# Moving the conditioning vector, conv scratch and running square sum of the first phases from SBUF to PSUM

A Trainium2 kernel in raw Bass, reviewed for correctness before it was run.

## The reference

~~~python
import jax, jax.numpy as jnp
from jax import lax
import numpy as np
D_MODEL = 1024
BATCH = 1
SEQ = 256
DEPTH = 2
N_MIXERS = 2
CONV_WIDTH = 3
MLA_HEADS = 8
Q_LORA = 384
KV_LORA = 256
QK_NOPE = 128
QK_ROPE = 64
QK_HEAD = QK_NOPE + QK_ROPE
V_HEAD = 128
ROPE_THETA = 10000.0
ATTN_BLOCK = 128
PEER_HEADS = 8
PEER_KEYS = 128
PEER_EXPERTS = PEER_KEYS * PEER_KEYS
PEER_DKEY = 256
PEER_HALF = PEER_DKEY // 2
PEER_TOPK = 16
PEER_CHUNK = 128
NORM_EPS = 1e-6
kernel_name = "hybrid_shortconv_mla_peer_adaln"
def rms_norm(x, g):
    xf = x.astype(jnp.float32)
    y = xf * lax.rsqrt(jnp.mean(xf * xf, axis=-1, keepdims=True) + NORM_EPS)
    return (y * g.astype(jnp.float32)).astype(x.dtype)
def modulate(x, g, shift, scale):
    return rms_norm(x, g) * (1 + scale[:, None, :]) + shift[:, None, :]
def short_conv_mixer(h, w_in, w_conv, w_out):
    b_gate, c_gate, v = jnp.split(h @ w_in, 3, axis=-1)
    u = c_gate * v
    conv = lax.conv_general_dilated(
        u, w_conv[:, None, :].astype(u.dtype), window_strides=(1,),
        padding=[(CONV_WIDTH - 1, 0)], dimension_numbers=("NWC", "WIO", "NWC"),
        feature_group_count=D_MODEL)
    return (b_gate * conv) @ w_out
def apply_rope(x, cos, sin):
    half = x.shape[-1] // 2
    x1, x2 = x[..., :half], x[..., half:]
    return jnp.concatenate([x1 * cos - x2 * sin, x1 * sin + x2 * cos], axis=-1)
def mla_mixer(h, positions, w_in, q_a_g, kv_a_g, w_qb, w_kvb, q_g, k_g, w_out):
    B, S, _ = h.shape
    q_lat, kv_lat, k_rope = jnp.split(h @ w_in, [Q_LORA, Q_LORA + KV_LORA], axis=-1)
    q = (rms_norm(q_lat, q_a_g) @ w_qb).reshape(B, S, MLA_HEADS, QK_HEAD)
    kv = (rms_norm(kv_lat, kv_a_g) @ w_kvb).reshape(B, S, MLA_HEADS, QK_NOPE + V_HEAD)
    k_nope, v = kv[..., :QK_NOPE], kv[..., QK_NOPE:]
    k = jnp.concatenate(
        [k_nope, jnp.broadcast_to(k_rope[:, :, None, :], (B, S, MLA_HEADS, QK_ROPE))], axis=-1)
    q = rms_norm(q, q_g)
    k = rms_norm(k, k_g)
    inv_freq = ROPE_THETA ** (-jnp.arange(0, QK_ROPE, 2, dtype=jnp.float32) / QK_ROPE)
    ang = positions[..., None].astype(jnp.float32) * inv_freq
    cos = jnp.cos(ang)[:, :, None, :].astype(h.dtype)
    sin = jnp.sin(ang)[:, :, None, :].astype(h.dtype)
    q = jnp.concatenate([q[..., :QK_NOPE], apply_rope(q[..., QK_NOPE:], cos, sin)], axis=-1)
    k = jnp.concatenate([k[..., :QK_NOPE], apply_rope(k[..., QK_NOPE:], cos, sin)], axis=-1)
    scale = QK_HEAD ** -0.5
    outs = []
    for start in range(0, S, ATTN_BLOCK):
        end = start + ATTN_BLOCK
        s = jnp.einsum("bqhd,bkhd->bhqk", q[:, start:end], k[:, :end]).astype(jnp.float32) * scale
        mask = (start + jnp.arange(ATTN_BLOCK))[:, None] >= jnp.arange(end)[None, :]
        p = jax.nn.softmax(jnp.where(mask, s, -jnp.inf), axis=-1).astype(v.dtype)
        outs.append(jnp.einsum("bhqk,bkhd->bqhd", p, v[:, :end]))
    o = jnp.concatenate(outs, axis=1).reshape(B, S, MLA_HEADS * V_HEAD)
    return o @ w_out
def peer_mixer(h, w_q, subkeys, u_tab, v_tab):
    B, S, D = h.shape
    tokens = h.reshape(-1, PEER_CHUNK, D)
    def chunk_fn(xc):
        C = xc.shape[0]
        q = (xc @ w_q).reshape(C, PEER_HEADS, 2, PEER_HALF)
        s = jnp.einsum("chpd,hpnd->chpn", q, subkeys).astype(jnp.float32)
        top_s, top_i = lax.top_k(s, PEER_TOPK)
        cand = top_s[:, :, 0, :, None] + top_s[:, :, 1, None, :]
        best_s, best_pos = lax.top_k(cand.reshape(C, PEER_HEADS, PEER_TOPK * PEER_TOPK), PEER_TOPK)
        ia = jnp.take_along_axis(top_i[:, :, 0], best_pos // PEER_TOPK, axis=-1)
        ib = jnp.take_along_axis(top_i[:, :, 1], best_pos % PEER_TOPK, axis=-1)
        expert = ia * PEER_KEYS + ib
        g = jax.nn.softmax(best_s, axis=-1).astype(xc.dtype)
        act = jax.nn.gelu(jnp.einsum("chkd,cd->chk", u_tab[expert], xc), approximate=False) * g
        return jnp.einsum("chk,chkd->cd", act, v_tab[expert])
    return lax.map(chunk_fn, tokens).reshape(B, S, D)
def setup_inputs(seed: int = 0) -> dict:
    key = jax.random.key(seed)
    ks = jax.random.split(key, 24)
    f32 = jnp.float32
    n_conv = (DEPTH + N_MIXERS - 1) // N_MIXERS
    n_mla = DEPTH // N_MIXERS
    D = D_MODEL
    def nrm(k, shape, std):
        return jax.random.normal(k, shape, f32) * std
    def gain(k, shape):
        return 1.0 + 0.02 * jax.random.normal(k, shape, f32)
    x = jax.random.normal(ks[0], (BATCH, SEQ, D), f32)
    c = jax.random.normal(ks[1], (BATCH, D), f32)
    positions = jnp.broadcast_to(jnp.arange(SEQ, dtype=jnp.int32)[None, :], (BATCH, SEQ))
    return {
        "x": x,
        "c": c,
        "positions": positions,
        "tok_norm": gain(ks[2], (DEPTH, D)),
        "ch_norm": gain(ks[3], (DEPTH, D)),
        "ada_w": nrm(ks[4], (DEPTH, D, 6 * D), 0.5 * D ** -0.5),
        "ada_b": nrm(ks[5], (DEPTH, 6 * D), 0.02),
        "conv_in_w": nrm(ks[6], (n_conv, D, 3 * D), D ** -0.5),
        "conv_w": nrm(ks[7], (n_conv, CONV_WIDTH, D), CONV_WIDTH ** -0.5),
        "conv_out_w": nrm(ks[8], (n_conv, D, D), D ** -0.5),
        "mla_in_w": nrm(ks[9], (n_mla, D, Q_LORA + KV_LORA + QK_ROPE), D ** -0.5),
        "q_a_norm": gain(ks[10], (n_mla, Q_LORA)),
        "kv_a_norm": gain(ks[11], (n_mla, KV_LORA)),
        "q_b_w": nrm(ks[12], (n_mla, Q_LORA, MLA_HEADS * QK_HEAD), Q_LORA ** -0.5),
        "kv_b_w": nrm(ks[13], (n_mla, KV_LORA, MLA_HEADS * (QK_NOPE + V_HEAD)), KV_LORA ** -0.5),
        "q_norm": gain(ks[14], (n_mla, QK_HEAD)),
        "k_norm": gain(ks[15], (n_mla, QK_HEAD)),
        "mla_out_w": nrm(ks[16], (n_mla, MLA_HEADS * V_HEAD, D), (MLA_HEADS * V_HEAD) ** -0.5),
        "peer_q_w": nrm(ks[17], (DEPTH, D, PEER_HEADS * PEER_DKEY), D ** -0.5),
        "peer_subkeys": nrm(ks[18], (DEPTH, PEER_HEADS, 2, PEER_KEYS, PEER_HALF), PEER_HALF ** -0.5),
        "peer_u": nrm(ks[19], (DEPTH, PEER_EXPERTS, D), D ** -0.5),
        "peer_v": nrm(ks[20], (DEPTH, PEER_EXPERTS, D), 0.5),
    }
def reference(x, c, positions, tok_norm, ch_norm, ada_w, ada_b, conv_in_w, conv_w, conv_out_w,
              mla_in_w, q_a_norm, kv_a_norm, q_b_w, kv_b_w, q_norm, k_norm, mla_out_w,
              peer_q_w, peer_subkeys, peer_u, peer_v):
    c_act = jax.nn.silu(c)
    for i in range(DEPTH):
        mod = c_act @ ada_w[i] + ada_b[i]
        sh1, sc1, g1, sh2, sc2, g2 = jnp.split(mod, 6, axis=-1)
        h = modulate(x, tok_norm[i], sh1, sc1)
        j = i // N_MIXERS
        if i % N_MIXERS == 0:
            y = short_conv_mixer(h, conv_in_w[j], conv_w[j], conv_out_w[j])
        else:
            y = mla_mixer(h, positions, mla_in_w[j], q_a_norm[j], kv_a_norm[j], q_b_w[j],
                          kv_b_w[j], q_norm[j], k_norm[j], mla_out_w[j])
        x = x + g1[:, None, :] * y
        h = modulate(x, ch_norm[i], sh2, sc2)
        x = x + g2[:, None, :] * peer_mixer(h, peer_q_w[i], peer_subkeys[i], peer_u[i], peer_v[i])
    return x
_drawn_inputs = setup_inputs
def setup_inputs(seed=0):
    import zlib
    import numpy as np
    out = dict(_drawn_inputs(seed))
    spreads = {}
    factors = {'tok_norm': 3.017,
     'ch_norm': 19.67,
     'q_a_norm': 8.0,
     'kv_a_norm': 8.0,
     'q_norm': 8.0,
     'k_norm': 8.0}
    for name, (base, spread) in spreads.items():
        noise = np.random.default_rng([zlib.crc32(name.encode()), seed]).standard_normal(out[name].shape)
        drawn = base * np.exp(spread * noise) if base else spread * noise
        out[name] = __import__('jax').numpy.asarray(drawn.astype(out[name].dtype))
    for name, factor in factors.items():
        out[name] = (out[name] * factor).astype(out[name].dtype)
    return out
~~~

## The kernel before

This version passed the check below.

Parts that the change does not touch are left out, as marked.

~~~python
from contextlib import ExitStack
import numpy as np
import concourse.bass as bass
from concourse import mybir
F32 = mybir.dt.float32
F32R = mybir.dt.float32r
BF16 = mybir.dt.bfloat16
F16 = mybir.dt.float16
U32 = mybir.dt.uint32
I32 = mybir.dt.int32
ALU = mybir.AluOpType
ACT = mybir.ActivationFunctionType
AX = mybir.AxisListType
P = 128
D = 1024
KB = D // P
T = 256
TT = T // P
HEADS = 8
Q_LORA, KV_LORA, ROPE, NOPE, VH = 384, 256, 64, 128, 128
HALF_ROPE = ROPE // 2
QB, KVB = Q_LORA // P, KV_LORA // P
KEYS, TOPK = 128, 16
PAIRS = 2 * HEADS
SEL = HEADS * TOPK
EPS = 1e-6
QK_HEAD = NOPE + ROPE
RAW = 4
HI, LO = 4, 2
HI_LEAD = HI - 1
ADA = 4
ADA_FIRST = 40
QUART = KEYS // 4
AHEAD = QUART
GT = 16
DUP = 4
STEPS = ((0, 1), (2,), (3, 4), (5,))
QUAD = 4
CANDS = 64
CAND_ROWS = ((0, 0, 1, 16), (16, 1, 3, 8), (40, 4, 4, 4), (56, 8, 8, 1))
G_SCALE = 2.0 ** 14
NEG = -3.0e38
C_ID, C_ONE, C_MASK = 0, 128, 256
C_HEAD = 640
C_GROUP = C_HEAD + 15
C_FIRST = C_GROUP + 12
C_SPREAD = C_FIRST + 8
C_FREQ = C_SPREAD + 2 * P
C_N = C_FREQ + 1
V_TOK, V_CH, V_ADAB, V_CONV, V_QA, V_KVA, V_QN, V_KN = 0, 16, 32, 128, 152, 155, 157, 160
V_N = 164
STAGES = [("conv_in", 24), ("conv_out", 8), ("sel0", 24), ("ahead0", 24), ("mix0", 192), ("last0", 32),
# ... lines 53 to 63 left out
WIDTHS = {BASE["q_b"] + _j: 2 * Q_LORA for _j in range(6)} | {BASE["k_b"] + _j: 2 * KV_LORA for _j in range(4)}
TWO_PI = 2.0 * np.pi
# ... lines 66 to 68 left out
ROUND = 12582912.0
def program(nc, xT_in, c_in, pos_in, vec_in, con_in, ada_in, pan_in, key_in, iota_in, u_in, v_in, out):
    ctx = ExitStack()
    with ctx:
        def sb(name, shape, dt=F32):
            return ctx.enter_context(nc.sbuf_tensor(name, shape, dt))
        def sem(name):
            return ctx.enter_context(nc.semaphore(name))
# ... lines 77 to 99 left out
        hot_a = sb("hot_a", [P, 2, QUART * GT], BF16)
        hot_g = sb("hot_g", [P, 2, 2 * QUART * GT], F16)
        w32 = sb("w32", [P, 2 * T])
        wt_hi = sb("wt_hi", [P, 2, 2 * T], F32R)
        wt_lo = sb("wt_lo", [P, 2, 2 * T], F32R)
        zero = sb("zero", [P, P], F32R)
        warm_to = sb("warm_to", [P, 1])
        act32 = ring_g[:, 0:2048]
        s_sb = ring_g[:, 2048:3200].rearrange("p (e n) -> p e n", e=3)
        pT = ring_g[:, 3200:3968].rearrange("p (e n) -> p e n", e=2)
        cosb = ring_g[:, 3584:3840]
        sinb = ring_g[:, 3840:4096]
        rms = ring_g[:, 4096:4608]
        rstd = ring_g[:, 4608:5120]
        q_sb = ring_g[:, 5120:5632].rearrange("p (e n) -> p e n", e=2)
        ang = ring_g[:, 7296:7552]
        tmp = ring_g[:, 7552:7808]
        posi = ring_g[:, 7808:8064].bitcast(I32)
        ada = arena[:, 10240:10240 + ADA * D].rearrange("p (a d) -> p a d", d=D)
        sq = arena[:, 0:2048]
        c_sb = arena[:, 2048:2048 + T]
        u_pad = arena[:, 2560:2560 + T + 2]
        conv_t = arena[:, 3072:3072 + T]
        sq_sum = arena[:, 3328:3328 + T]
        qn = arena[:, 0:2048]
        qr = arena[:, 2048:3072]
        kn = arena[:, 3072:5120]
        kr = arena[:, 5120:6144]
        vv = arena[:, 6144:8192]
        sqn = arena[:, 8192:10240]
        sqr = arena[:, 10240:11264]
        rotq = arena[:, 8192:9216]
        rot = arena[:, 11264:12288]
        sqk = arena[:, 12288:14336]
        sqkr = arena[:, 14336:14848]
        qz = arena[:, 12288:16384]
        kraw = act32[:, 0:512]
        lat = act32[:, 512:512 + 5 * T]
        smax = sb("smax", [P, 3, 2])
        ssum = sb("ssum", [P, 3, 2])
        topv = arena[:, 0:TT * 2 * TOPK]
        work = arena[:, 3072:3072 + 2 * TT * P]
        cand = arena[:, 512:512 + TT * CANDS]
        cwork = arena[:, 1024:1024 + TT * CANDS]
        dec_f = arena[:, 2048:2048 + SEL * QUAD].bitcast(BF16)
        keyx = arena[:, 12288:12288 + TT * SEL].bitcast(BF16)
        row_f = arena[:, 12544:12544 + TT * SEL]
        col_f = arena[:, 12800:12800 + TT * SEL]
        from_f = arena[:, 13056:13056 + TT * SEL]
        iota_w = arena[:, 5120:5120 + KEYS * GT // 2].bitcast(BF16)
        eq = arena[:, 13312:13312 + SEL * TOPK].bitcast(BF16)
        eab = arena[:, 6144:6144 + TT * 2 * SEL]
        esum = arena[:, 6656:6656 + 16]
        top_i = arena[:, 10240:10752].bitcast(U32).rearrange("p (t n) -> p t n", t=TT)
        best_v = arena[:, 10752:11008].rearrange("p (t n) -> p t n", t=TT)
        best_p = arena[:, 11008:11264].bitcast(U32).rearrange("p (t n) -> p t n", t=TT)
        gate = arena[:, 11264:11520].rearrange("p (t n) -> p t n", t=TT)
        dec_u = arena[:, 11520:12032].bitcast(U32).rearrange("p (x n) -> p x n", x=2)
        keys = arena[:, 8192:8192 + PAIRS * KEYS]
        yrow = arena[:, 0:TT * D]
        ps = [ctx.enter_context(nc.psum_tensor(f"bank{b}", [P, 512], F32)) for b in range(8)]
        PAN = ps[0:2]
        STAT = ps[2]
        SC = ps[3:5]
        TR = ps[5:7]
        OV = ps[7]
        YB = ps[2:6]
        GB = ps[6:8]
        BC = [ps[b] for b in (0, 1, 3, 4, 5, 6)]
        ident = con[:, C_ID:C_ID + P]
        ones = con[:, C_ONE:C_ONE + P]
        s_const = sem("constants_landed")
        s_iota = sem("later_constants_landed")
        s_eps = sem("eps_set")
        s_key = sem("subkeys_landed")
        s_out = sem("output_stored")
        s_pos = sem("positions_landed")
        landed = [sem(f"panel_landed{i}") for i in range(RAW)]
        hi_done = sem("panel_hi_ready")
        lo_done = sem("panel_lo_ready")
        pan_done = sem("panel_multiplied")
        evac = {n: sem(f"evacuated_{n}") for n, _ in STAGES}
        ada_landed = [sem(f"ada_landed{i}") for i in range(ADA)]
        ada_used = sem("ada_rows_used")
        ada1_landed = sem("ada1_landed")
        ada1_used = sem("ada1_used")
        ada_seen = sem("ada_slot_seen_free")
        s_silu = sem("silu_c_ready")
        x_ready = sem("x_ready")
        sq_ready = sem("squares_ready")
        sum_ready = sem("square_sums_ready")
        rms_ready = sem("rms_ready")
        sq_block = sem("block_squares_ready")
        sq_summed = sem("square_blocks_summed")
        scaled = sem("x_scaled")
# ... lines 195 to 253 left out
        def _(sp):
            def load(src, index, stage, j, unroll=0, it=0, width=D):
                slot, _, _, n = ring(stage, j, unroll, it)
                sp.wait_ge(lo_done, n)
                sp.dma_start(raw[:, slot, 0:width], src[bass.ds(index, 1), :, 0:width].rearrange("o p n -> p (o n)")
                             ).then_inc(landed[slot], 16)
            def load_panel(stage, j, unroll=0, it=0, width=D):
                load(pan_in, it * unroll + (DENSE[stage] + j), stage, j, unroll, it, width)
            def load_ada(n, row, slot):
                sp.wait_ge(ada_used, n + 1)
                sp.dma_start(ada[:, slot, :], ada_in[bass.ds(row, 1)].rearrange("o p n -> p (o n)")
                             ).then_inc(ada_landed[slot], 16)
            def load_experts(l):
                k0 = KEYS * l
# ... lines 268 to 284 left out
                with sp.Fori(0, 8) as it:
                    for j in range(4):
                        load(v_in, it * 4 + (k0 + 3 * QUART + j), f"last{l}", j, 4, it)
            sp.dma_start(crow[:], c_in.partition_broadcast(P)).then_inc(s_const, 16)
            sp.dma_start(vec[:], vec_in).then_inc(s_const, 16)
            sp.dma_start(xT[:], xT_in).then_inc(s_const, 16)
            sp.dma_start(con[:, 0:C_MASK], con_in[:, 0:C_MASK]).then_inc(s_const, 16)
            for first in (KB, 0):
# ... lines 293 to 327 left out
            sp.wait_ge(x_ready, 4)
            sp.dma_start(out, xT[:]).then_inc(s_out, 16)
            sp.wait_ge(s_out, 16)
        @block.tensor
        def _(pe):
            def product(bank, slots, col0, kb, act0, halves=None):
                for k in range(kb):
                    if halves and k % (KB // 2) == 0:
# ... lines 336 to 342 left out
            def wait_panel(stage, j, unroll=0, it=0):
                slots = wait_split(stage, j, unroll, it)
                pe.wait_ge(evac[stage], it * unroll + (j + 1))
                return slots
            def full_panel(stage, j, unroll=0, it=0, halves=None):
                slots = wait_panel(stage, j, unroll, it)
                product(PAN[j % 2][:, 0:T], slots, 0, KB, 0, halves).then_inc(pan_done, 1)
            def square_sums(n):
                for t in range(TT):
# ... lines 352 to 356 left out
            def block_square_sum(n):
                pe.wait_ge(sq_summed, n // 2)
                pe.matmul(STAT[:, 0:T], ones, sq_sum, start=True, stop=True).then_inc(sum_ready, 1)
            def wait_split(stage, j, unroll, it):
                slot, lo_slot, _, n = ring(stage, j, unroll, it)
                pe.wait_ge(lo_done, n + RAW)
                return slot, lo_slot
            def u_panel(l, stage, j, unroll, it, nth, bank, halves=None):
                slots = wait_split(stage, j, unroll, it)
                pe.wait_ge(pan_read[l], nth)
                product(bank[:, 0:T], slots, 0, KB, 0, halves).then_inc(pan_done, 1)
            def v_panel(stage, j, unroll, it, par, e):
                slots = wait_split(stage, j, unroll, it)
# ... lines 370 to 397 left out
            def peer(l):
# ... lines 399 to 449 left out
                for t in range(TT):
                    pe.wait_ge((y0_copied, y1_copied)[t], l + 1)
                    for g in range(2):
# ... lines 453 to 457 left out
                        mm.then_inc(yt_done, 1)
            def latent_sums(bank, n, k0, blocks):
                pe.wait_ge(lat_sq, n)
                for k in range(blocks):
                    mm = pe.matmul(bank[:, 0:T], ones, sqn[:, (k0 + k) * T:(k0 + k + 1) * T],
                                   start=(k == 0), stop=(k == blocks - 1))
                mm.then_inc(lat_sum, 1)
            def head_sums(bank, n, nope, rope):
                pe.wait_ge(head_sq, n)
                for h in range(HEADS):
# ... lines 468 to 473 left out
            def attention():
# ... lines 475 to 481 left out
                for j in range(6):
                    slots = wait_panel("q_b", j)
                    product(PAN[j % 2][:, 0:T], slots, 0, QB, 0)
                    product(PAN[j % 2][:, T:2 * T], slots, Q_LORA, QB, 0).then_inc(pan_done, 1)
                pe.wait_ge(act_ready, 2)
                for j in range(4):
                    slots = wait_panel("k_b", j)
                    product(PAN[j % 2][:, 0:T], slots, 0, KVB, QB)
                    product(PAN[j % 2][:, T:2 * T], slots, KV_LORA, KVB, QB).then_inc(pan_done, 1)
                head_sums(OV, 1, sqn, [(sqr[:, (2 * x + i) * T:(2 * x + i + 1) * T], C_GROUP + 4 - 4 * i)
                                       for x in range(2) for i in range(2)])
# ... lines 493 to 573 left out
        def _(act):
            def split_hi(stage, j, unroll=0, it=0):
                slot, _, count, n = ring(stage, j, unroll, it)
                width = D if unroll else WIDTHS.get(BASE[stage] + j, D)
                act.wait_ge(landed[slot], count)
                act.wait_ge(pan_done, n)
                nc.scalar.copy(w_hi[:, slot, 0:width], raw[:, slot, 0:width]).then_inc(hi_done, 1)
            def split_act(n, c0, width):
                act.wait_ge(f32_ready, n)
                nc.scalar.copy(act_hi[:, c0:c0 + width], lat[:, c0:c0 + width]).then_inc(act_hi_ready, 1)
            def warm(func):
                nc.scalar.activation(warm_to[:], eps[:], func)
# ... lines 586 to 601 left out
            def residual_panels(stage):
                warm(ACT.Sqrt)
                for i in range(KB):
                    act.wait_ge(evac[stage], i + 3)
                    c = slice(i * T, (i + 1) * T)
                    nc.scalar.activation(sq[:, c], xT[:, c], ACT.Square).then_inc(sq_block, 1)
                    if i + HI_LEAD < KB:
                        split_hi(stage, i + HI_LEAD)
            def gelu(l, stage, j, unroll, it, bank, slot):
                act.wait_ge(pan_done, ring(stage, j, unroll, it)[3] + HI)
                nc.scalar.activation(ring_g[:, bass.ds(slot * T, T)], bank[:, 0:T], ACT.Gelu).then_inc(pan_read[l], 1)
            def copy_gates(quarter, par, count, token0):
                act.wait_ge(g_done, count + 2)
# ... lines 615 to 624 left out
            def split_weighted(par, count):
                act.wait_ge(w_mul, count)
                nc.scalar.copy(wt_hi[:, par, :], w32[:]).then_inc(wt_hi_ready, 1)
            def peer(l):
                rms_of(2 * l + 2)
# ... lines 630 to 635 left out
                with act.Fori(0, 2) as it:
                    for h in range(4):
                        for j in range(3):
                            i = 3 * h + j
                            split_hi(f"sel{l}", i + HI_LEAD, 12, it)
                            if j < 2:
                                act.wait_ge(pan_done, ring(f"sel{l}", i, 12, it)[3] + HI)
                                nc.scalar.copy(q_sb[:, j, :], PAN[i % 2][:, 0:T]).then_inc(pan_read[l], 1)
                            else:
                                gelu(l, f"sel{l}", i, 12, it, PAN[i % 2], it * 4 + h)
# ... lines 646 to 675 left out
                for q in range(3):
                    with act.Fori(0, 8) as it:
                        for s in range(2):
                            j = 64 * q + 4 * s
                            split_hi(f"mix{l}", j + HI_LEAD, 8, it)
                            gelu(l, f"mix{l}", j, 8, it, PAN[0], it * 4 + 2 * s)
                            split_hi(f"mix{l}", j + 1 + HI_LEAD, 8, it)
                            split_hi(f"mix{l}", j + 2 + HI_LEAD, 8, it)
                            gelu(l, f"mix{l}", j + 2, 8, it, PAN[1], it * 4 + (2 * s + 1))
                            copy_first(q + 1, it * 2 + (64 * l + 16 * (q + 1) + s + 1), (it * 2 + s) * GT)
                            split_weighted(1 - s, it * 2 + (64 * l + 16 * q + s + 2))
                            split_hi(f"mix{l}", j + 3 + HI_LEAD, 8, it)
                def last_body(it, end):
                    for s in range(2):
                        if not (end and s and l):
                            split_hi(f"last{l}", 2 * s + HI_LEAD, 4, it)
                        if not (end and s):
                            split_weighted(1 - s, it * 2 + (64 * l + 48 + s + 2))
                        if not (end and l):
                            split_hi(f"last{l}", 2 * s + 1 + HI_LEAD, 4, it)
                with act.Fori(0, 7) as it:
                    last_body(it, False)
                last_body(7, True)
                act.wait_ge(pan_done, ring(f"last{l}", 31)[3] + HI)
                for n in range(2):
                    i = nc.scalar.mul(yrow[:, n * 512:(n + 1) * 512], YB[n][:], 1.0 / G_SCALE)
                i.then_inc(y0_copied, 1)
                if l == 0:
                    warm(ACT.Sqrt)
                    for t in range(TT):
                        act.wait_ge(yt_added, 2 * t + 2)
                        squares(t)
            act.sem_inc(g_read, 2)
            act.wait_ge(s_const, 64)
            nc.scalar.activation(crow[:], crow[:], ACT.Silu).then_inc(s_silu, 1)
            for t in range(TT):
                squares(t)
            act.wait_ge(s_eps, 1)
            warm(ACT.Sqrt)
            rms_of(1)
            for j in range(2):
                split_hi("conv_in", j)
            normalise(1, 0, 0)
            split_hi("conv_in", 2)
            with act.Fori(0, 2) as it:
                for b in range(4):
                    for j in range(3):
                        split_hi("conv_in", 3 * b + j + HI_LEAD, 12, it)
            act.wait_ge(conv_gated, 1)
            for half in range(2):
                c = slice(half * D, (half + 1) * D)
                nc.scalar.copy(act_hi[:, c], act32[:, c]).then_inc(conv_hi, 1)
            residual_panels("conv_out")
            peer(0)
            rms_of(3)
            normalise(3, 1, 0)
            for j in range(7):
                split_hi("mla_in", j + HI_LEAD)
                if j == 3:
                    act.wait_ge(lat_in, 1)
                    nc.scalar.activation(sqn[:, 0:QB * T], lat[:, 0:QB * T], ACT.Square).then_inc(lat_sq, 1)
                if j == 5:
                    act.wait_ge(lat_sum, 1)
                    nc.scalar.activation(rms[:, 0:T], OV[:, 0:T], ACT.Sqrt, bias=eps[:], scale=1.0 / Q_LORA
                                         ).then_inc(lat_rms, 1)
                    act.wait_ge(lat_in, 2)
# ... lines 742 to 744 left out
            act.wait_ge(lat_sum, 2)
            nc.scalar.activation(rms[:, T:2 * T], STAT[:, 0:T], ACT.Sqrt, bias=eps[:], scale=1.0 / KV_LORA
                                 ).then_inc(lat_rms, 1)
            split_act(2, QB * T, KVB * T)
# ... lines 749 to 754 left out
            for j in range(4):
                split_hi("k_b", j + HI_LEAD)
                if j == 1:
                    act.wait_ge(evac["q_b"], 6 + 2)
                    nc.scalar.activation(sqn, qn, ACT.Square)
                    nc.scalar.activation(sqr, qr, ACT.Square).then_inc(head_sq, 1)
            split_hi("v_b", HI_LEAD)
            act.wait_ge(evac["k_b"], 4 + 2)
            nc.scalar.activation(sqk, kn, ACT.Square)
            nc.scalar.activation(sqkr, kraw, ACT.Square).then_inc(head_sq, 1)
            for i, bank in enumerate((OV, STAT)):
                act.wait_ge(head_sum, i + 1)
                nc.scalar.activation(rms[0:HEADS, i * T:(i + 1) * T], bank[0:HEADS, 0:T], ACT.Sqrt,
                                     bias=eps[0:HEADS], scale=1.0 / QK_HEAD).then_inc(head_rms, 1)
            warm(ACT.Exp)
            split_hi("v_b", 1 + HI_LEAD)
# ... lines 771 to 777 left out
            for i in range(HEADS + 3):
                if 2 <= i <= HEADS + 1:
                    act.wait_ge(p_tr, i - 1)
                    nc.scalar.copy(pT[:, i % 2, :], TR[i % 2][:, 0:384]).then_inc(p_copied, 1)
                if i < HEADS:
                    act.wait_ge(s_masked, i + 1)
# ... lines 784 to 788 left out
                if i >= 3:
                    h = i - 3
                    act.wait_ge(o_done, h + 1)
                    nc.scalar.copy(act_hi[:, h * T:(h + 1) * T], (OV, STAT)[h % 2][:, 0:T]).then_inc(o_hi, 1)
            residual_panels("mla_out")
            peer(1)
        @block.gpsimd
        def _(pool):
            def split_lo(stage, j, unroll=0, it=0):
# ... lines 798 to 801 left out
                pool.tensor_tensor(w_lo[:, lo_slot, 0:width], raw[:, slot, 0:width],
                                   w_hi[:, slot, 0:width].bitcast(F32), ALU.subtract).then_inc(lo_done, 1)
            def select_panels(l):
                with pool.Fori(0, 6) as it:
# ... lines 806 to 818 left out
            with pool.Fori(0, 96 - ADA_FIRST) as it:
                pool.wait_ge(ada1_used, it + 1)
                pool.sem_inc(ada_seen, 1)
                pool.dma_start(ada1[:], ada_in[bass.ds(it + ADA_FIRST, 1)].rearrange("o p n -> p (o n)")
                               ).then_inc(ada1_landed, 16)
            pool.wait_ge(lo_done, ring("mla_in", 0)[3] + RAW)
# ... lines 825 to 829 left out
            with pool.Fori(0, 2) as it:
                for j in range(4):
                    split_lo("mla_out", j, 4, it)
            select_panels(1)
        @block.vector
        def _(dve):
            def split_lo(stage, j, unroll=0, it=0):
                slot, lo_slot, _, n = ring(stage, j, unroll, it)
                width = D if unroll else WIDTHS.get(BASE[stage] + j, D)
                dve.wait_ge(hi_done, n)
                dve.wait_ge(pan_done, n + HI - LO)
                dve.tensor_tensor(w_lo[:, lo_slot, 0:width], raw[:, slot, 0:width], w_hi[:, slot, 0:width].bitcast(F32),
                                  ALU.subtract).then_inc(lo_done, 1)
            def split_act(n, c0, width):
                dve.wait_ge(act_hi_ready, n)
                dve.tensor_tensor(act_lo[:, c0:c0 + width], lat[:, c0:c0 + width],
                                  act_hi[:, c0:c0 + width].bitcast(F32), ALU.subtract).then_inc(act_ready, 1)
            def wait_product(stage, j, unroll=0, it=0):
                dve.wait_ge(pan_done, ring(stage, j, unroll, it)[3] + HI)
            def mod_col(l, s):
                return l * 48 + s * KB
            def modulation(col, n):
                dve.drain()
                dve.tensor_tensor(mod[:, bass.ds(col, n)], ada_sum[:, 0:n], vec[:, bass.ds(col + V_ADAB, n)], ALU.add)
                dve.drain()
            def ada_row(row, step, it, j):
                slot = row % ADA
                dve.wait_ge(ada_landed[slot], it * (step // ADA * 16) + 16 * (row // ADA + 1))
                dve.tensor_tensor_reduce(out=ada[:, slot, :], in0=ada[:, slot, :], in1=crow[:], scale=1.0,
                                         scalar=0.0, op0=ALU.mult, op1=ALU.add, accum_out=ada_sum[:, j:j + 1]
                                         ).then_inc(ada_used, 1)
            def ada1_row(n, j):
                dve.wait_ge(ada1_landed, n * 16 + 16)
                dve.tensor_tensor_reduce(out=ada1[:], in0=ada1[:], in1=crow[:], scale=1.0, scalar=0.0, op0=ALU.mult,
                                         op1=ALU.add, accum_out=ada_sum[:, j:j + 1]).then_inc(ada1_used, 1)
            def inverse_rms(n):
                dve.wait_ge(rms_ready, n)
                dve.reciprocal(rstd[:, 0:T], rms[:, 0:T])
            def scale_x(l, g0, s0, release=True):
                sc = mod_col(l, s0 + 1)
                dve.scalar_tensor_tensor(out=gain[:], in0=mod[:, sc:sc + KB], scalar=1.0, in1=vec[:, g0:g0 + KB],
                                         op0=ALU.add, op1=ALU.mult)
                dve.drain()
                for half in range(2):
                    for k in range(half * KB // 2, (half + 1) * KB // 2):
                        c = slice(k * T, (k + 1) * T)
                        dve.scalar_tensor_tensor(out=act32[:, c], in0=xT[:, c], scalar=gain[:, k:k + 1],
                                                 in1=rstd[:, 0:T], op0=ALU.mult, op1=ALU.mult)
                    dve.drain()
                    if release:
                        dve.sem_inc(scaled, 1)
            def normalised_lo(n, l, s0):
                sh = mod_col(l, s0)
                for half in range(2):
                    dve.wait_ge(norm_hi, 2 * n - 1 + half)
                    for k in range(half * KB // 2, (half + 1) * KB // 2):
                        c = slice(k * T, (k + 1) * T)
                        i = dve.scalar_tensor_tensor(out=act_lo[:, c], in0=act32[:, c], scalar=mod[:, sh + k:sh + k + 1],
                                                     in1=act_hi[:, c].bitcast(F32), op0=ALU.add, op1=ALU.subtract)
                    i.then_inc(norm_ready, 1)
            def add_to_x(stage, l, last_count):
                dve.drain()
                dve.sem_inc(evac[stage], 2)
                dve.memset(sq_sum, 0.0)
                with dve.Fori(0, 2) as it:
                    for j in range(4):
                        if l == 0:
                            ada_row(32 + j, 4, it, j)
                        wait_product(stage, j, 4, it)
                        xk = xT[:, bass.ds((it * 4 + j) * T, T)]
                        dve.scalar_tensor_tensor(out=xk, in0=PAN[j % 2][:, 0:T],
                                                 scalar=mod[:, bass.ds(it * 4 + (j + mod_col(l, 2)), 1)], in1=xk,
                                                 op0=ALU.mult, op1=ALU.add).then_inc(evac[stage], 1)
                        dve.drain()
                        dve.wait_ge(sq_block, it * 4 + (8 * l + j + 1))
                        dve.tensor_tensor(sq_sum, sq_sum, sq[:, bass.ds((it * 4 + j) * T, T)], ALU.add)
                    if l == 0:
                        modulation(it * 4 + 32, 4)
                dve.drain()
                dve.sem_inc(sq_summed, 1)
                dve.sem_inc(x_ready, 1)
            def best_first(sets, release=0):
                for src, vals, _, _ in sets:
                    dve.max(vals[:, 0:8], src)
                dve.drain()
                for src, vals, idx, _ in sets:
                    dve.max_index(idx[:, 0:8], vals[:, 0:8], src)
                for i, (src, vals, _, spare) in enumerate(sets):
                    r = dve.match_replace(spare, vals[:, 0:8], src, NEG)
                    if i % TT == TT - 1 and i < release * TT:
                        r.then_inc(sc_used, 1)
                dve.drain()
            def best_second(sets):
                for _, vals, _, spare in sets:
                    dve.max(vals[:, 8:16], spare)
                dve.drain()
                for _, vals, idx, spare in sets:
                    dve.max_index(idx[:, 8:16], vals[:, 8:16], spare)
                dve.drain()
            def select(l):
# ... lines 930 to 939 left out
                def add_halves():
                    for c0, i0, rows, width in CAND_ROWS:
                        dve.tensor_tensor(cands[:, :, c0:c0 + rows * width].rearrange("p t (i j) -> p t i j", j=width),
                                          tops[:, :, 0, i0:i0 + rows].unsqueeze(3).broadcast_to([P, TT, rows, width]),
                                          tops[:, :, 1, 0:width].unsqueeze(2).broadcast_to([P, TT, rows, width]), ALU.add)
                    dve.drain()
                for h in range(HEADS):
# ... lines 947 to 1036 left out
            def add_gates(quarter, nth, token0):
# ... lines 1038 to 1043 left out
                i.then_inc(g_read, 1)
            def weigh(slot, key, count):
                dve.drain()
                dve.wait_ge(g_read, count)
                dve.tensor_tensor(w32[:], ring_g[:, bass.ds(slot * T, 2 * T)], arena[:, bass.ds(key * T, 2 * T)],
                                  ALU.mult).then_inc(w_mul, 1)
            def split_weighted(par, count):
                dve.wait_ge(wt_hi_ready, count)
# ... lines 1052 to 1150 left out
            def attention():
# ... lines 1152 to 1174 left out
                for j in range(7):
                    wait_product("mla_in", j)
                    dst = lat[:, j * T:(j + 1) * T] if j < 5 else kraw[:, (j - 5) * T:(j - 4) * T]
                    dve.tensor_copy(dst, PAN[j % 2][:, 0:T]).then_inc(evac["mla_in"], 1)
                    if j in (QB - 1, QB + KVB - 1):
                        dve.drain()
# ... lines 1181 to 1188 left out
                for j in range(6):
                    wait_product("q_b", j)
                    dve.tensor_copy(arena[:, j * 2 * T:(j + 1) * 2 * T], PAN[j % 2][:]).then_inc(evac["q_b"], 1)
                dve.drain()
                dve.sem_inc(evac["k_b"], 2)
                for j in range(4):
                    wait_product("k_b", j)
                    dve.tensor_copy(kn[:, j * 2 * T:(j + 1) * 2 * T], PAN[j % 2][:]).then_inc(evac["k_b"], 1)
                dve.wait_ge(head_rms, 1)
                dve.reciprocal(rstd[0:HEADS, 0:T], rms[0:HEADS, 0:T]).then_inc(head_rstd, 1)
# ... lines 1199 to 1234 left out
                for i in range(HEADS + 3):
                    if 1 <= i <= HEADS:
# ... lines 1237 to 1240 left out
                        for t, (c0, c1) in enumerate(((0, P), (P, 3 * P))):
                            n = dve.tensor_scalar(s_sb[:, h % 3, c0:c1], s_sb[:, h % 3, c0:c1],
                                                  ssum[:, h % 3, t:t + 1], None, ALU.mult)
                        n.then_inc(p_norm, 1)
                    if i < HEADS:
                        h = i
                        dve.wait_ge(s_done, h + 1)
                        dve.tensor_tensor(s_sb[:, h % 3, :], SC[h % 2][:, 0:384], con[:, C_MASK:C_MASK + 384], ALU.add)
                        dve.drain()
                        for t, (c0, c1) in enumerate(((0, P), (P, 3 * P))):
                            dve.tensor_reduce(smax[:, h % 3, t:t + 1], s_sb[:, h % 3, c0:c1], AX.X, ALU.max)
                        dve.drain()
                        dve.tensor_scalar(smax[:, h % 3, :], smax[:, h % 3, :], -float(QK_HEAD) ** -0.5, None, ALU.mult
                                          ).then_inc(s_masked, 1)
                    if i >= 3:
                        h = i - 3
                        dve.wait_ge(o_hi, h + 1)
                        c = slice(h * T, (h + 1) * T)
                        dve.tensor_tensor(act_lo[:, c], (OV, STAT)[h % 2][:, 0:T], act_hi[:, c].bitcast(F32),
                                          ALU.subtract).then_inc(o_copied, 1)
                add_to_x("mla_out", 1, 3)
            dve.memset(eps[:], EPS)
            dve.memset(zero[:].bitcast(F32), 0.0)
            dve.memset(u_pad[:, 0:2], 0.0).then_inc(s_eps, 1)
            dve.sem_inc(lo_done, RAW)
            dve.sem_inc(ada_used, ADA)
            dve.sem_inc(ada1_used, 1)
            dve.sem_inc(sc_used, 2)
            dve.wait_ge(s_const, 64)
            dve.wait_ge(s_silu, 1)
            with dve.Fori(0, 2) as it:
                for j in range(4):
                    ada_row(j, 4, it, j)
                modulation(it * 4 + KB, 4)
            inverse_rms(1)
            scale_x(0, V_TOK, 0, release=False)
            with dve.Fori(0, 2) as it:
                for j in range(4):
                    ada_row(KB + j, 4, it, j)
                modulation(it * 4, 4)
            dve.sem_inc(scaled, 2)
            normalised_lo(1, 0, 0)
            dve.sem_inc(evac["conv_in"], 2)
            with dve.Fori(0, 2) as it:
                for b in range(4):
                    ada_row(16 + 2 * b, 8, it, 2 * (b % 2))
                    wait_product("conv_in", 3 * b, 12, it)
                    dve.tensor_copy(c_sb, PAN[3 * b % 2][:, 0:T]).then_inc(evac["conv_in"], 1)
                    ada_row(17 + 2 * b, 8, it, 2 * (b % 2) + 1)
                    if b % 2:
                        modulation(it * 8 + (16 + 4 * (b // 2)), 4)
                    dve.drain()
                    wait_product("conv_in", 3 * b + 1, 12, it)
                    dve.tensor_tensor(u_pad[:, 2:2 + T], PAN[(3 * b + 1) % 2][:, 0:T], c_sb, ALU.mult
                                      ).then_inc(evac["conv_in"], 1)
                    dve.drain()
                    tap = lambda i: vec[:, bass.ds(it * 4 + (V_CONV + i * KB + b), 1)]
                    dve.tensor_scalar(conv_t, u_pad[:, 0:T], tap(0), None, ALU.mult)
                    for i in (1, 2):
                        dve.drain()
                        dve.scalar_tensor_tensor(out=conv_t, in0=u_pad[:, i:i + T], scalar=tap(i), in1=conv_t,
                                                 op0=ALU.mult, op1=ALU.add)
                    dve.drain()
                    wait_product("conv_in", 3 * b + 2, 12, it)
                    k = bass.ds((it * 4 + b) * T, T)
                    dve.tensor_tensor(act32[:, k], PAN[(3 * b + 2) % 2][:, 0:T], conv_t, ALU.mult
                                      ).then_inc(evac["conv_in"], 1)
            dve.drain()
            dve.sem_inc(conv_gated, 1)
            for half in range(2):
                dve.wait_ge(conv_hi, half + 1)
                c = slice(half * D, (half + 1) * D)
# ... lines 1313 to 1318 left out
def shape_constants():
# ... lines 1320 to 1332 left out
    con[:, C_FREQ] = np.tile(freq.astype(np.float32), 4)
    return con
def kernel(x, c, positions, tok_norm, ch_norm, ada_w, ada_b, conv_in_w, conv_w, conv_out_w,
# ... lines 1336 to 1357 left out
    rope_in = [np.tile(mla_in_w[0][:, lora + h * HALF_ROPE:lora + (h + 1) * HALF_ROPE], (1, 4)) for h in range(2)]
# ... lines 1359 to 1367 left out
    ropes = lambda v: [np.tile(v[NOPE + h * HALF_ROPE:NOPE + (h + 1) * HALF_ROPE], 4)[:, None] for h in range(2)]
# ... lines 1369 to 1387 left out
    ins = [nc.dram_tensor("in_" + n, a.shape, mybir.dt.from_np(a.dtype), kind="ExternalInput").ap() for n, a in arrays.items()]
    out = nc.dram_tensor("out", (P, KB * T), F32, kind="ExternalOutput").ap()
# ... lines 1390 to 1393 left out
~~~

## The change

During conditioning, the short convolution and the residual add, several Vector-engine instructions take two SBUF inputs and so compete with GpSimd for the shared SBUF port. The change puts one input of those instructions in PSUM banks that are idle at that time. silu(c) goes to a two-bank tensor over banks 5 and 6, the padded conv input and the adaLN row sums go to bank 7, and the running sum of squares goes to bank 4. ScalarE copies silu(c) back to `crow` for later adaLN rows, and the residual loop is unrolled so its first block seeds the sum without a memset.

~~~diff
--- before.py
+++ after.py
@@ -117,9 +117,8 @@
         posi = ring_g[:, 7808:8064].bitcast(I32)
         ada = arena[:, 10240:10240 + ADA * D].rearrange("p (a d) -> p a d", d=D)
         sq = arena[:, 0:2048]
         c_sb = arena[:, 2048:2048 + T]
-        u_pad = arena[:, 2560:2560 + T + 2]
         conv_t = arena[:, 3072:3072 + T]
         sq_sum = arena[:, 3328:3328 + T]
         qn = arena[:, 0:2048]
         qr = arena[:, 2048:3072]
@@ -156,17 +155,24 @@
         gate = arena[:, 11264:11520].rearrange("p (t n) -> p t n", t=TT)
         dec_u = arena[:, 11520:12032].bitcast(U32).rearrange("p (x n) -> p x n", x=2)
         keys = arena[:, 8192:8192 + PAIRS * KEYS]
         yrow = arena[:, 0:TT * D]
-        ps = [ctx.enter_context(nc.psum_tensor(f"bank{b}", [P, 512], F32)) for b in range(8)]
+        banks = lambda b, n: ctx.enter_context(nc.psum_tensor(f"bank{b}", [P, n * 512], F32))
+        ps = [banks(b, 1) for b in range(5)]
+        pair = banks(5, 2)
+        ps += [pair[:, 0:512], pair[:, 512:1024], banks(7, 1)]
         PAN = ps[0:2]
         STAT = ps[2]
         SC = ps[3:5]
         TR = ps[5:7]
         OV = ps[7]
         YB = ps[2:6]
         GB = ps[6:8]
         BC = [ps[b] for b in (0, 1, 3, 4, 5, 6)]
+        silu_c = pair[:]
+        u_pad = ps[7][:, 0:T + 2]
+        conv_sum = ps[7][:, T + 2:T + 6]
+        sq_part = ps[4][:, 0:T]
         ident = con[:, C_ID:C_ID + P]
         ones = con[:, C_ONE:C_ONE + P]
         s_const = sem("constants_landed")
         s_iota = sem("later_constants_landed")
@@ -706,11 +712,12 @@
                         act.wait_ge(yt_added, 2 * t + 2)
                         squares(t)
             act.sem_inc(g_read, 2)
             act.wait_ge(s_const, 64)
-            nc.scalar.activation(crow[:], crow[:], ACT.Silu).then_inc(s_silu, 1)
+            nc.scalar.activation(silu_c, crow[:], ACT.Silu).then_inc(s_silu, 1)
             for t in range(TT):
                 squares(t)
+            nc.scalar.copy(crow[:], silu_c)
             act.wait_ge(s_eps, 1)
             warm(ACT.Sqrt)
             rms_of(1)
             for j in range(2):
@@ -847,17 +854,17 @@
             def wait_product(stage, j, unroll=0, it=0):
                 dve.wait_ge(pan_done, ring(stage, j, unroll, it)[3] + HI)
             def mod_col(l, s):
                 return l * 48 + s * KB
-            def modulation(col, n):
-                dve.drain()
-                dve.tensor_tensor(mod[:, bass.ds(col, n)], ada_sum[:, 0:n], vec[:, bass.ds(col + V_ADAB, n)], ALU.add)
+            def modulation(col, n, sums=ada_sum):
+                dve.drain()
+                dve.tensor_tensor(mod[:, bass.ds(col, n)], sums[:, 0:n], vec[:, bass.ds(col + V_ADAB, n)], ALU.add)
                 dve.drain()
             def ada_row(row, step, it, j):
                 slot = row % ADA
                 dve.wait_ge(ada_landed[slot], it * (step // ADA * 16) + 16 * (row // ADA + 1))
-                dve.tensor_tensor_reduce(out=ada[:, slot, :], in0=ada[:, slot, :], in1=crow[:], scale=1.0,
-                                         scalar=0.0, op0=ALU.mult, op1=ALU.add, accum_out=ada_sum[:, j:j + 1]
+                dve.tensor_tensor_reduce(out=ada[:, slot, :], in0=ada[:, slot, :], in1=silu_c, scale=1.0,
+                                         scalar=0.0, op0=ALU.mult, op1=ALU.add, accum_out=conv_sum[:, j:j + 1]
                                          ).then_inc(ada_used, 1)
             def ada1_row(n, j):
                 dve.wait_ge(ada1_landed, n * 16 + 16)
                 dve.tensor_tensor_reduce(out=ada1[:], in0=ada1[:], in1=crow[:], scale=1.0, scalar=0.0, op0=ALU.mult,
@@ -889,23 +896,24 @@
                     i.then_inc(norm_ready, 1)
             def add_to_x(stage, l, last_count):
                 dve.drain()
                 dve.sem_inc(evac[stage], 2)
-                dve.memset(sq_sum, 0.0)
-                with dve.Fori(0, 2) as it:
-                    for j in range(4):
-                        if l == 0:
-                            ada_row(32 + j, 4, it, j)
-                        wait_product(stage, j, 4, it)
-                        xk = xT[:, bass.ds((it * 4 + j) * T, T)]
-                        dve.scalar_tensor_tensor(out=xk, in0=PAN[j % 2][:, 0:T],
-                                                 scalar=mod[:, bass.ds(it * 4 + (j + mod_col(l, 2)), 1)], in1=xk,
-                                                 op0=ALU.mult, op1=ALU.add).then_inc(evac[stage], 1)
-                        dve.drain()
-                        dve.wait_ge(sq_block, it * 4 + (8 * l + j + 1))
-                        dve.tensor_tensor(sq_sum, sq_sum, sq[:, bass.ds((it * 4 + j) * T, T)], ALU.add)
+                for j in range(KB):
                     if l == 0:
-                        modulation(it * 4 + 32, 4)
+                        ada_row(32 + j, 0, 0, j % 4)
+                    wait_product(stage, j)
+                    xk = xT[:, j * T:(j + 1) * T]
+                    dve.scalar_tensor_tensor(out=xk, in0=PAN[j % 2][:, 0:T], scalar=mod[:, mod_col(l, 2) + j:mod_col(l, 2) + j + 1],
+                                             in1=xk, op0=ALU.mult, op1=ALU.add).then_inc(evac[stage], 1)
+                    dve.drain()
+                    dve.wait_ge(sq_block, 8 * l + j + 1)
+                    sqk = sq[:, j * T:(j + 1) * T]
+                    if j == 0:
+                        dve.tensor_copy(sq_part, sqk)
+                    else:
+                        dve.tensor_tensor(sq_part if j < KB - 1 else sq_sum, sq_part, sqk, ALU.add)
+                    if l == 0 and j % 4 == 3:
+                        modulation(29 + j, 4, conv_sum)
                 dve.drain()
                 dve.sem_inc(sq_summed, 1)
                 dve.sem_inc(x_ready, 1)
             def best_first(sets, release=0):
@@ -1270,15 +1278,15 @@
             dve.wait_ge(s_silu, 1)
             with dve.Fori(0, 2) as it:
                 for j in range(4):
                     ada_row(j, 4, it, j)
-                modulation(it * 4 + KB, 4)
+                modulation(it * 4 + KB, 4, conv_sum)
             inverse_rms(1)
             scale_x(0, V_TOK, 0, release=False)
             with dve.Fori(0, 2) as it:
                 for j in range(4):
                     ada_row(KB + j, 4, it, j)
-                modulation(it * 4, 4)
+                modulation(it * 4, 4, conv_sum)
             dve.sem_inc(scaled, 2)
             normalised_lo(1, 0, 0)
             dve.sem_inc(evac["conv_in"], 2)
             with dve.Fori(0, 2) as it:
@@ -1287,9 +1295,9 @@
                     wait_product("conv_in", 3 * b, 12, it)
                     dve.tensor_copy(c_sb, PAN[3 * b % 2][:, 0:T]).then_inc(evac["conv_in"], 1)
                     ada_row(17 + 2 * b, 8, it, 2 * (b % 2) + 1)
                     if b % 2:
-                        modulation(it * 8 + (16 + 4 * (b // 2)), 4)
+                        modulation(it * 8 + (16 + 4 * (b // 2)), 4, conv_sum)
                     dve.drain()
                     wait_product("conv_in", 3 * b + 1, 12, it)
                     dve.tensor_tensor(u_pad[:, 2:2 + T], PAN[(3 * b + 1) % 2][:, 0:T], c_sb, ALU.mult
                                       ).then_inc(evac["conv_in"], 1)
~~~

## The check

The check is the build for the chip, then a run in the instruction-level simulator with its race detector on. The run must end, and the outputs must be finite and agree with the reference within bounds. The ways it can end:

A. it passes
B. a data race: two accesses to the same memory (SBUF, PSUM or DRAM) that nothing orders, a PSUM bank conflict among them
C. a semaphore race: a wait that different increments can meet, or an increment or clear that is not ordered with a wait and can change what the wait sees
D. deadlock or hang: instructions wait on each other for ever, whether the build finds the cycle, the simulator stops, or the run times out
E. NaN or inf turns up in an output or on the way
F. wrong values: finite, but they differ from the reference by more than the check allows
G. a read of memory that was never written or still holds another tile's data, or an access out of bounds
H. the build refuses the kernel: no space, an operand or instruction that the hardware rules do not allow, or a check of the builder such as low-precision accumulation
I. the chip stops the program with an error

## The review, before the run

**silu_c, banks 5 and 6 (least trusted).** ScalarE writes it with `nc.scalar.activation(silu_c, crow[:], ACT.Silu).then_inc(s_silu, 1)`. The Vector engine waits `s_silu` 1 and then reads it in every `ada_row`. That write-to-read pair is ordered.

The new `nc.scalar.copy(crow[:], silu_c)` is a different matter. It runs after two `squares(t)`, with no wait between it and the Vector reads.

Timing makes overlap very likely. After `s_silu` the Vector engine has eight `ada_row` calls of 1024 fp32 elements. At one element per cycle, 0.96 GHz, each takes over 1 µs. ScalarE needs about 2 µs for the squares and another 1 µs for the copy, so the copy falls among those rows. Both engines then read banks 5 and 6 on all four quadrants.

The Trainium skill's PSUM page says two engines on one bank and quadrant collide even when both only read, and that ScalarE with VectorE was measured doing so. Nothing here keeps them apart: the Vector engine waits for the Silu, not for the copy. The visible older code keeps such readers apart. In attention, for instance, the Vector engine reads `(OV, STAT)[h % 2]` only after `o_hi`.

**Same copy, same engine.** The copy reads what Silu wrote on ScalarE, with no drain and no wait on `s_silu`. Elsewhere dependent Vector instructions are separated by `dve.drain()`. The two squares probably give enough distance on silicon, but a detector that requires a completion edge would still object. No comparable ScalarE read-after-write is visible in the earlier code.

**crow.** On the Vector engine only `ada1_row` reads it now. By then the Vector engine has passed `rms_ready`, which ScalarE raises after the copy. Safe for that reader.

**conv_sum, bank 7.** All 40 `ada_row` calls (8 + 8 + 16 + 8) write `conv_sum`, and every matching `modulation` passes it. The default `ada_sum` remains for the `ada1` rows. `modulation` drains on both sides. The accumulator output now lands in PSUM as fp32, which leaves a small legality risk.

**u_pad, bank 7.** The memset writes columns 0 and 1, and each block writes 2 to 257. Drains separate the write from the taps, and the taps from the next write. `conv_sum` occupies columns 258 to 261, so nothing overlaps. Each instruction has at most one PSUM tensor input (`PAN` with `c_sb`, `u_pad` with `conv_t`).

**sq_part, bank 4.** Block 0 copies, blocks 1 to 6 add in place, and block 7 writes `sq_sum`. Each trip drains before reading the sum. For l = 1 this is `SC[1]`, whose last score the Vector engine has already consumed. TensorE's block-sum matmul waits `sq_summed`, which follows a drain, so later uses of banks 4 to 7 should be ordered behind it.

**Counts.** `ada_row(32 + j, 0, 0, j % 4)` waits 144 for rows 32–35 and 160 for rows 36–39, as the loop did. `modulation(29 + j, 4, conv_sum)` fires at j = 3 and 7, giving columns 32 and 36. `evac` still receives 2 + 8, and `sq_block` waits are 8l + j + 1. No new cycle of waits.

**Allocation and names.** 5 + 2 + 1 banks equal 8. Slices of `pair` index like the old tensors. The local `sqk` in `add_to_x` shadows the outer one only inside that function.

**Numerics.** fp32 throughout. Dropping the zero seed changes nothing that matters.

The open place is `nc.scalar.copy(crow[:], silu_c)`. It needs to finish before `s_silu` is raised, or the copy should read a source the Vector engine is not reading.

Chances: A 34%, B 53%, C 1%, D 1%, E 1%, F 2%, G 1%, H 6%, I 1%.
Forecast: B.

## The result

The version failed with a data race.

~~~text
RaceCondition: Single-core race (core 0)
READ(bank5) without proper synchronization with prior op WRITE(bank5) which is Activation instruction #1, but this READ is only synchronized with Activation instructions through #0.
Prior Instruction I-6788 : ACT Activation wait:S[constants_landed]>=64 out=[dt.float32@bank5_set:[[1024, 128], [1, 1024]]] in=[dt.float32@crow_set:[[1024, 128], [1, 1024]], 0, 1, 0] func=ActivationFunctionType.Silu  update:S[silu_c_ready]++1
Current Instruction I-6791 : ACT TensorCopy out=[dt.float32@crow_set:[[1024, 128], [1, 1024]]] in=[dt.float32@bank5_set:[[1024, 128], [1, 1024]]] 
~~~

## The repair

A later version passed the same check. Against the failing version:

~~~diff
--- before.py
+++ after.py
@@ -707,22 +707,23 @@
                     i = nc.scalar.mul(yrow[:, n * 512:(n + 1) * 512], YB[n][:], 1.0 / G_SCALE)
                 i.then_inc(y0_copied, 1)
                 if l == 0:
                     warm(ACT.Sqrt)
                     for t in range(TT):
                         act.wait_ge(yt_added, 2 * t + 2)
                         squares(t)
             act.sem_inc(g_read, 2)
             act.wait_ge(s_const, 64)
-            nc.scalar.activation(silu_c, crow[:], ACT.Silu).then_inc(s_silu, 1)
+            nc.scalar.activation(crow[:], crow[:], ACT.Silu).then_inc(s_silu, 1)
+            act.wait_ge(s_silu, 1)
+            nc.scalar.copy(silu_c, crow[:]).then_inc(s_silu, 1)
             for t in range(TT):
                 squares(t)
-            nc.scalar.copy(crow[:], silu_c)
             act.wait_ge(s_eps, 1)
             warm(ACT.Sqrt)
             rms_of(1)
             for j in range(2):
                 split_hi("conv_in", j)
             normalise(1, 0, 0)
             split_hi("conv_in", 2)
             with act.Fori(0, 2) as it:
                 for b in range(4):
@@ -853,22 +854,22 @@
                                   act_hi[:, c0:c0 + width].bitcast(F32), ALU.subtract).then_inc(act_ready, 1)
             def wait_product(stage, j, unroll=0, it=0):
                 dve.wait_ge(pan_done, ring(stage, j, unroll, it)[3] + HI)
             def mod_col(l, s):
                 return l * 48 + s * KB
             def modulation(col, n, sums=ada_sum):
                 dve.drain()
                 dve.tensor_tensor(mod[:, bass.ds(col, n)], sums[:, 0:n], vec[:, bass.ds(col + V_ADAB, n)], ALU.add)
                 dve.drain()
-            def ada_row(row, step, it, j):
+            def ada_row(row, step, it, j, by=silu_c):
                 slot = row % ADA
                 dve.wait_ge(ada_landed[slot], it * (step // ADA * 16) + 16 * (row // ADA + 1))
-                dve.tensor_tensor_reduce(out=ada[:, slot, :], in0=ada[:, slot, :], in1=silu_c, scale=1.0,
+                dve.tensor_tensor_reduce(out=ada[:, slot, :], in0=ada[:, slot, :], in1=by, scale=1.0,
                                          scalar=0.0, op0=ALU.mult, op1=ALU.add, accum_out=conv_sum[:, j:j + 1]
                                          ).then_inc(ada_used, 1)
             def ada1_row(n, j):
                 dve.wait_ge(ada1_landed, n * 16 + 16)
                 dve.tensor_tensor_reduce(out=ada1[:], in0=ada1[:], in1=crow[:], scale=1.0, scalar=0.0, op0=ALU.mult,
                                          op1=ALU.add, accum_out=ada_sum[:, j:j + 1]).then_inc(ada1_used, 1)
             def inverse_rms(n):
                 dve.wait_ge(rms_ready, n)
                 dve.reciprocal(rstd[:, 0:T], rms[:, 0:T])
@@ -1272,22 +1273,23 @@
             dve.memset(u_pad[:, 0:2], 0.0).then_inc(s_eps, 1)
             dve.sem_inc(lo_done, RAW)
             dve.sem_inc(ada_used, ADA)
             dve.sem_inc(ada1_used, 1)
             dve.sem_inc(sc_used, 2)
             dve.wait_ge(s_const, 64)
             dve.wait_ge(s_silu, 1)
             with dve.Fori(0, 2) as it:
                 for j in range(4):
-                    ada_row(j, 4, it, j)
+                    ada_row(j, 4, it, j, crow[:])
                 modulation(it * 4 + KB, 4, conv_sum)
             inverse_rms(1)
             scale_x(0, V_TOK, 0, release=False)
+            dve.wait_ge(s_silu, 2)
             with dve.Fori(0, 2) as it:
                 for j in range(4):
                     ada_row(KB + j, 4, it, j)
                 modulation(it * 4, 4, conv_sum)
             dve.sem_inc(scaled, 2)
             normalised_lo(1, 0, 0)
             dve.sem_inc(evac["conv_in"], 2)
             with dve.Fori(0, 2) as it:
                 for b in range(4):
~~~

## Which parts matter

Each of these was run through the same check:

- only the part of the repair at lines 716 to 719 (from `nc.scalar.activation(silu_c, crow[:], ACT.Silu).then_inc(s_silu, 1)`) of the failing version: failed with a data race ("PsumBankConflict: PSUM bank conflict (core 0): DVE READ(bank5) and the earlier Activation WRITE(bank5) both use PSUM bank 5, partitions 0-31, and nothing orders them: the earlier instruction is Activation instruction #2 and engine DVE is only synchronized with Activation instructions through #1. Two engines may not access one 2048-byte PSUM bank within the same 32-partition quadrant at the same time, reads included and whether or not their bytes overlap (here partitions 0-127 on Activation and 0-127 on DVE): the bank is one single-ported RAM per partitio")
- only the part of the repair at lines 862 to 865 (from `def ada_row(row, step, it, j):`) of the failing version: failed with a data race, as before
- only the part of the repair at lines 1285 to 1285 (from `with dve.Fori(0, 2) as it:`) of the failing version: failed with a data race, as before
- the repair without its part at lines 716 to 719 (from `nc.scalar.activation(silu_c, crow[:], ACT.Silu).then_inc(s_silu, 1)`) of the failing version: failed with a data race, as before
- the repair without its part at lines 1281 to 1281 (from `ada_row(j, 4, it, j)`) of the failing version: failed with a data race ("PsumBankConflict: PSUM bank conflict (core 0): DVE READ(bank5) and the earlier Activation WRITE(bank5) both use PSUM bank 5, partitions 0-31, and nothing orders them: the earlier instruction is Activation instruction #2 and engine DVE is only synchronized with Activation instructions through #1. Two engines may not access one 2048-byte PSUM bank within the same 32-partition quadrant at the same time, reads included and whether or not their bytes overlap (here partitions 0-127 on Activation and 0-127 on DVE): the bank is one single-ported RAM per partitio")
- the repair without its part at lines 1285 to 1285 (from `with dve.Fori(0, 2) as it:`) of the failing version: passed the check

## Why

**The fault.** Two ScalarE instructions use `silu_c`, the two-bank tensor over banks 5 and 6. The first writes it: `nc.scalar.activation(silu_c, crow[:], ACT.Silu).then_inc(s_silu, 1)`. The second reads it back: `nc.scalar.copy(crow[:], silu_c)`. Between them stands only the `squares(t)` loop, and nothing there makes ScalarE wait on `s_silu`.

For this read after a write, the tool did not count program order on one engine as a completion edge. The Silu is Activation instruction #1 (I-6788). At the copy (I-6791), ScalarE is "only synchronized with Activation instructions through #0". The work of the squares loop in between does not alter that. Before the change nothing read the Silu's result back on ScalarE in this place, because the Silu wrote `crow` in place and, in the code shown, only the Vector engine read it. The hazard came in with the copy-back.

**A second fault behind it.** The Vector engine waits `s_silu` 1, which the Silu alone satisfies, and then reads `silu_c` in eight `ada_row` calls. The ScalarE copy that follows the Silu touches bank 5, and nothing shown orders it with those reads.

The run with only lines 716 to 719 repaired shows this. The copy now writes bank 5 as instruction #2, the Vector engine is synchronized through #1, and the tool reports `PsumBankConflict`. In the failing version the copy reads bank 5 instead of writing it. The tool's text says "reads included", so that pair should also be refused, but the run stopped before any such report, so this is not run.

**What cures it.** Lines 716 to 719 put the Silu back into `crow`, add `act.wait_ge(s_silu, 1)`, and then copy `crow` to `silu_c`. The wait is the completion edge that was missing. Without this part the run fails as before.

Line 1281, `ada_row(j, 4, it, j, crow[:])`, makes the first eight rows read SBUF, so they do not touch bank 5 while ScalarE writes it. Without it the bank conflict appears. The new `by` parameter at lines 862 to 865 does nothing alone (its run failed as before); it lets line 1281 pass `crow[:]`.

**What the check does not need.** The repair without `dve.wait_ge(s_silu, 2)` passed. A likely reason is that the Vector engine has by then gone through `inverse_rms(1)`, which waits `rms_ready`, and ScalarE calls `rms_of(1)` after the copy in program order. The body of `rms_of` is left out, so this is an inference. The wait states the order directly and would keep it if that path changed.

These lines cure both orderings and do not merely silence the checker: the readers of `silu_c` now come after its writer has completed, and ScalarE no longer reads `silu_c` back. The bank 7 scratch, the bank 4 running sum and the unrolled `add_to_x` stay as the change left them, and the repaired version passed with them.

## On a chip

The reported read-back may be harmless on silicon: the Trainium skill's VectorE page measured stale same-engine reads between consecutive Vector operations and found that one intervening Vector operation removed the staleness, but the ScalarE PSUM case is not measured there. The unordered ScalarE and Vector reads of banks 5 and 6 would do harm if they overlap in time, since the PSUM page of the Trainium skill reports a collision error and wrong data for that very pairing. Whether they overlap depends on when the ada rows land, which nothing shown settles.

## The review in hindsight

The letter was right and the review pointed at the right line. Its paragraph headed "Same copy, same engine" holds the step that matches the message: "a detector that requires a completion edge would still object."

It ranked the two suspicions the other way round, giving most weight to the collision with the Vector engine's reads. That suspicion is supported by the partial run with only lines 716 to 719, where the Vector engine is likewise ordered only behind the Silu.

One real flaw is the closing remedy: "It needs to finish before `s_silu` is raised, or the copy should read a source the Vector engine is not reading." Moving the increment onto the copy would leave the copy reading the Silu's output on the same engine with no wait, so the reported race would remain. The review's own paragraph on the same engine had already named that wait as missing. A 34% chance for a pass was also generous, with two orderings that no line shown establishes.

## What to carry to other kernels

When a change makes an engine read back what it wrote itself, look for a wait that really covers the producer's completion or an explicit drain; program order, even with other instructions between, did not satisfy the race detector here. When a buffer moves from SBUF to PSUM, recheck every pair of engines on its banks, reads against reads included, and ask which instruction each wait really covers. After the first race is cured, trace the same buffer again, because a second unordered pair can stand behind the first.
